# A change to a kernel

A Trainium2 kernel in raw Bass. Each change is traced through the code before it is run; then its result is given, and at the end why.

## The inputs

From the reference program:

~~~python
D_MODEL = 1024
BATCH = 1
SEQ = 512
DEPTH = 1
GRID_W = 64
CTX_LEN = 256
ATTN_HEADS = 4
ATTN_QK_DIM = 64
ATTN_V_DIM = 2 * ATTN_QK_DIM
ATTN_WIDTH = ATTN_HEADS * ATTN_V_DIM
QKV_WIDTH = 3 * ATTN_WIDTH
AXIS_DIM = ATTN_QK_DIM // 2
ROPE_THETA = 10000.0
Q_BLOCK = 128
POOL_WIDTH = D_MODEL - ATTN_WIDTH
POOL_WINDOWS = (2, 4, 8, 16)
N_POOL_GROUPS = len(POOL_WINDOWS)
POOL_GROUP = POOL_WIDTH // N_POOL_GROUPS
IN_WIDTH = QKV_WIDTH + POOL_WIDTH
N_EXPERTS = 64
TOP_K = 8
N_GROUPS = 8
TOPK_GROUPS = 4
EXPERT_DIM = 256
SHARED_DIM = 256
ROUTED_SCALE = 2.5
EXPERT_BLOCK = 256
EPS = 1e-6
kernel_name = "hybrid_diffattn_pool_moe_dit_layer"
_drawn_inputs = setup_inputs
def setup_inputs(seed: int = 0) -> dict:
    key = jax.random.key(seed)
    ks = jax.random.split(key, 32)
    f32 = jnp.float32
    L, D, E, F, FS = DEPTH, D_MODEL, N_EXPERTS, EXPERT_DIM, SHARED_DIM
    def nrm(k, shape, scale=1.0):
        return jax.random.normal(k, shape, f32) * scale
    def gain(k, shape, s=0.05):
        return 1.0 + s * jax.random.normal(k, shape, f32)
    return {
        "x": nrm(ks[0], (BATCH, SEQ, D)),
        "c": nrm(ks[1], (BATCH, D)),
        "ctx": nrm(ks[2], (BATCH, CTX_LEN, D)),
        "c_ctx": nrm(ks[3], (D,)),
        "w_ada": nrm(ks[4], (L, D, 6 * D), D ** -0.5),
        "b_ada": nrm(ks[5], (L, 6 * D), 0.01),
        "g_pre_mix": gain(ks[6], (L, D)),
        "g_post_mix": gain(ks[7], (L, D)),
        "g_pre_ffn": gain(ks[8], (L, D)),
        "g_post_ffn": gain(ks[9], (L, D)),
        "w_in": nrm(ks[10], (L, D, IN_WIDTH), D ** -0.5),
        "lambda_q1": nrm(ks[11], (L, ATTN_QK_DIM), 0.1),
        "lambda_k1": nrm(ks[12], (L, ATTN_QK_DIM), 0.1),
        "lambda_q2": nrm(ks[13], (L, ATTN_QK_DIM), 0.1),
        "lambda_k2": nrm(ks[14], (L, ATTN_QK_DIM), 0.1),
        "g_subln": gain(ks[15], (L, ATTN_V_DIM)),
        "w_pool": nrm(ks[16], (L, N_POOL_GROUPS, POOL_GROUP, POOL_GROUP), POOL_GROUP ** -0.5),
        "b_pool": nrm(ks[17], (L, POOL_WIDTH), 0.01),
        "pool_scale": gain(ks[18], (L, POOL_WIDTH), 0.1),
        "w_out": nrm(ks[19], (L, D, D), D ** -0.5),
        "w_router": nrm(ks[20], (L, D, E), D ** -0.5),
        "router_bias": nrm(ks[21], (L, E), 0.01),
        "w_e_gate": nrm(ks[22], (L, E, D, F), D ** -0.5),
        "w_e_up": nrm(ks[23], (L, E, D, F), D ** -0.5),
        "w_e_down": nrm(ks[24], (L, E, F, D), F ** -0.5),
        "w_sh_gate": nrm(ks[25], (L, D, FS), D ** -0.5),
        "w_sh_up": nrm(ks[26], (L, D, FS), D ** -0.5),
        "w_sh_down": nrm(ks[27], (L, FS, D), FS ** -0.5),
    }
def setup_inputs(seed=0):
    import zlib
    import numpy as np
    out = dict(_drawn_inputs(seed))
    spreads = {}
    factors = {}
    for name, (base, spread) in spreads.items():
        noise = np.random.default_rng([zlib.crc32(name.encode()), seed]).standard_normal(out[name].shape)
        drawn = base * np.exp(spread * noise) if base else spread * noise
        out[name] = __import__('jax').numpy.asarray(drawn.astype(out[name].dtype))
    for name, factor in factors.items():
        out[name] = (out[name] * factor).astype(out[name].dtype)
    return out
~~~

## The kernel

This version passes the check below. Parts that the changes do not touch are left out, as marked.

~~~python
from contextlib import ExitStack
import concourse.bass as bass
import numpy as np
from concourse import mybir
F32 = mybir.dt.float32
F32R = mybir.dt.float32r
I32 = mybir.dt.int32
U32 = mybir.dt.uint32
ALU = mybir.AluOpType
ACT = mybir.ActivationFunctionType
AX = mybir.AxisListType.X
P = 128
D = 1024
KD = D // P
T = 512
NT = T // P
# ... lines 17 to 21 left out
E = 64
TOPK = 8
F = 256
FJ = F // P
# ... lines 26 to 31 left out
FAR = 8192.0
NE = E + 1
SUB = 64
MAXB = 128
CW = KD * F
EW = 3 * CW
IOTA = 128
# ... lines 39 to 45 stand in the diff
C_IOTA = C_ONE + P
C_JLT = C_IOTA + IOTA
C_TOK = C_JLT + 64
C_U = C_TOK + NT
C_HALF = C_U + 1
# ... lines 51 to 55 left out
def constants():
# ... lines 57 to 71 left out
    for a in range(NT):
        c[:, C_TOK + a] = 2 * (a * P + p) - FAR
    c[:, C_U] = p
    c[:, C_HALF] = FAR + p // SUB
# ... lines 76 to 83 left out
    c[:, C_QUART] = 2 * FAR + p // 32
    return c, rope
def build(nc, a, hbuf, sums, out):
    with ExitStack() as ctx:
        def sb(name, shape, dt=F32):
            return ctx.enter_context(nc.sbuf_tensor(name, shape, dt))
        def sem(name):
            return ctx.enter_context(nc.semaphore(name))
        xres = sb("xres", [P, NT, D])
        cst = sb("cst", [P, NCONST])
        rows = sb("rows", [P, 4096])
        vec = sb("vec", [P, 192])
        lamtab = sb("lamtab", [P, 256])
        ntab = sb("ntab", [1, 1], I32)
        ltab = sb("ltab", [1, E], I32)
        slot_idx = sb("slot_idx", [P, 136], I32)
# ... lines 100 to 105 stand in the diff
                return first.enter_context(nc.sbuf_tensor(name, shape, dt))
            ring = sb1("ring", [P, 24576])
            actT = sb1("actT", [P, 6144])
            heads = sb1("heads", [P, 10240])
            rope = sb1("rope", [P, 2 * T])
        assert nc.sbuf_base == base
        with ExitStack() as second:
            def sb2(name, shape, dt=F32):
# ... lines 114 to 121 stand in the diff
            acc = sb3("acc", [P, 2, NT, D])
            fscr = sb3("fscr", [P, D])
        psum = ctx.enter_context(nc.psum_tensor("psum", [P, 4096], F32))
        pp = [psum[:, 1024 * i:1024 * i + 1024] for i in range(4)]
        lamv = lamtab[:, 0:256].rearrange("p (i n) -> p i n", i=4)
        tab = lamtab[0:1, 0:P + 16].bitcast(I32)
        ident = cst[:, C_ID:C_ID + P]
        ones = cst[:, C_ONE:C_ONE + P]
        w_in = ring[:, 8192:24576].rearrange("p (k n) -> p k n", k=KD)
        wa = [r.rearrange("p (k n) -> p k n", k=2)
              for r in (ring[:, 0:4096], ring[:, 4096:8192], heads[:, 0:4096], heads[:, 4096:8192])]
# ... lines 133 to 136 left out
        ctx_in = heads[:, 8192:10240].rearrange("p (c d) -> p c d", c=NC_)
        xn = rows[:, :].rearrange("p (b k q) -> p b k q", b=4, k=KD)
        hxT = actT[:, 0:4096].rearrange("p (k t) -> p k t", k=KD)
        hcT = actT[:, 4096:6144].rearrange("p (k t) -> p k t", k=KD)
        qT = heads[:, 0:2048].rearrange("p (h t) -> p h t", h=HEADS)
        kT = heads[:, 2048:5120].rearrange("p (h t) -> p h t", h=HEADS)
        pT = heads[:, 5120:7168].rearrange("p (g t) -> p g t", g=4)
        vv = heads[:, 7168:10240].rearrange("p (c n) -> p c n", c=NKEY)
# ... lines 145 to 154 left out
        y1 = ring[:, 20480:22528].rearrange("p (b n) -> p b n", b=2)
        hTt = [r.rearrange("p (k t) -> p k t", k=KD)
               for r in (rope[:, 0:1024], heads[:, 7168:8192], heads[:, 8192:9216], heads[:, 9216:10240])]
        oall = ring[:, 22528:24576].rearrange("p (t h n) -> p t h n", t=NT, h=HEADS)
        poolT = actT[:, 0:2048].rearrange("p (g t) -> p g t", g=4)
# ... lines 160 to 183 stand in the diff
        weq = heads[:, 3072:5120].rearrange("p (c k e) -> p c k e", c=NT, k=TOPK)
        slot_g = cst[:, C_TRI:C_TRI + 2 * 136].bitcast(I32)
# ... lines 186 to 192 stand in the diff
        sg = rows[:, 2048:2176]
        hmid = rows[:, 2304:2432]
        hTb = rows[:, 2560:2816].rearrange("p (b q) -> p b q", b=2)
        sc2 = vec[:, 0:16].rearrange("p (k s) -> p k s", s=2)
        c2 = vec[:, 16:32].rearrange("p (s k) -> p s k", s=2)
# ... lines 198 to 238 left out
        s_rb = sem("router_bias_loaded")
        s_wl = [sem(f"expert_loaded{i}") for i in range(NB)]
# ... lines 241 to 280 left out
        s_lg = sem("router_logits")
        s_lge = sem("router_exponentials")
        s_sel = sem("selection")
        s_e8 = sem("experts_in_order")
        s_wq = sem("scores_of_selected")
# ... lines 286 to 292 stand in the diff
        s_tab = sem("block_table")
        s_gi = sem("gather_indices_set")
        s_si = sem("scatter_indices_set")
        s_clr = sem("first_blocks_cleared")
        s_ab = sem("slot_onehots")
        s_tm = sem("slot_table_products")
        s_idx = sem("slot_table_kept")
        s_cgu = sem("gate_up_copied")
        s_cdn = sem("down_copied")
# ... lines 302 to 330 left out
        def _(sp):
            wada = kp(a["w_ada"][0], KD)
            sp.dma_start(ctx_in, a["ctx"].rearrange("b (c p) d -> p (b c) d", p=P)).then_inc(s_ctx, 16)
            sp.dma_start(xres[:], a["x"].rearrange("b (c p) d -> p (b c) d", p=P)).then_inc(s_x, 16)
            for i in range(4):
                sp.dma_start(wa[i], wada[:, 2 * i:2 * i + 2, 0:2 * D]).then_inc(s_wa[i], 16)
            win = kp(a["w_in"][0], KD)
            for i, c0 in enumerate((512, 0, 1536, 1024)):
                sp.dma_start(w_in[:, :, c0:c0 + 512], win[:, :, c0:c0 + 512]).then_inc(s_win[i], 16)
            sp.wait_ge(s_tp, NC_ + NT)
            sp.dma_start(wpool, a["w_pool"][0].rearrange("g c e -> c g e")).then_inc(s_wpool, 16)
            sp.wait_ge(s_pz, 1)
            sp.dma_start(part[0:1, :], a["b_ada"][0:1, 2 * D:6 * D]).then_inc(s_brow, 16)
            for k in range(KD):
                for i in range(2):
                    if k == 0:
                        sp.wait_ge(s_ad2, 1)
                    else:
                        sp.wait_ge(s_part[i], k)
                    sp.dma_start(wrow[i], wada[:, k, 2 * D + 2048 * i:2 * D + 2048 * i + 2048])\
                      .then_inc(s_wrow[i], 16)
            for i in range(2):
                sp.wait_ge(s_part[i], KD)
            for i, name in enumerate(("g_post_mix", "g_pre_ffn", "g_post_ffn")):
                sp.dma_start(grow[:, i, :], a[name].to_broadcast([P, D])).then_inc(s_grow, 16)
# ... lines 356 to 362 stand in the diff
                            a["w_sh_up"][0].rearrange("(p k) f -> p (k f)", k=KD),
                            a["w_sh_down"][0].rearrange("(j p) n -> p j n", j=FJ))
                else:
                    srcs = (a["w_e_gate"][0, n - 1].rearrange("(p k) f -> p (k f)", k=KD),
                            a["w_e_up"][0, n - 1].rearrange("(p k) f -> p (k f)", k=KD),
                            a["w_e_down"][0, n - 1].rearrange("(j p) n -> p j n", j=FJ))
                for s, src in enumerate(srcs):
                    o = (n % NB) * EW + s * CW
                    dst = wring[:, o:o + CW]
                    if s == 2:
                        dst = dst.rearrange("p (j n) -> p j n", j=FJ)
                    sp.dma_start(dst, src).then_inc(s_wl[n % NB], 16)
            def arrived(n):
                sp.wait_ge(s_wl[n % NB], 48 * (n // NB + 1))
                sp.sem_inc(s_w, 1)
            sp.wait_ge(s_zero, 1)
            sp.dma_start(sums[1].rearrange("(p r) (h n) -> p (r h) n", p=P, h=2),
                         zeros.rearrange("p (a n) -> p a n", a=1).to_broadcast([P, 2 * NT, 512]))\
              .then_inc(s_sum0, 16)
            sp.wait_ge(s_adr, 8)
            sp.wait_ge(s_adre, 8)
            load(0)
            sp.wait_ge(s_sum0, 16)
            arrived(0)
            for t in range(NT):
                sp.wait_ge(s_h, t + 1)
                sp.dma_start(hbuf[t * P:(t + 1) * P, :], y1[:, t % 2, :]).then_inc(s_hst[t % 2], 16)
            sp.wait_ge(s_hrs, NT)
            load(1)
            load(2)
            for i in range(2):
# ... lines 394 to 402 stand in the diff
                if n == NB:
                    sp.wait_ge(s_dn, NT)
                else:
                    if n == NB + 1:
                        sp.wait_ge(s_tab, 1)
                    sp.wait_ge(s_dn, sp.value_load(ltab[0:1, n - NB - 1:n - NB], min_val=NT + 2, max_val=MAXB + NT + 1))
                load(n)
            for n in range(NE - 2, NE):
                arrived(n)
            sp.wait_ge(s_routed, 1)
            for t in range(NT):
                for i in range(2):
                    sp.dma_start(acc[:, i, t, :], sums[i][t * P:(t + 1) * P, :]).then_inc(s_yin[t], 16)
            for t in range(NT):
                sp.wait_ge(s_fin, t + 1)
                sp.dma_start(out[0, t * P:(t + 1) * P, :], acc[:, 0, t, :]).then_inc(s_out, 16)
            sp.wait_ge(s_out, 16 * NT)
        @block.gpsimd
        def _(pool):
# ... lines 422 to 426 left out
            for i, name in enumerate(("lambda_q1", "lambda_k1", "lambda_q2", "lambda_k2")):
                pool.dma_start(lamv[:, i, :], a[name].to_broadcast([P, 64])).then_inc(s_small, 16)
# ... lines 429 to 431 left out
            for k in range(KD):
# ... lines 433 to 435 left out
                pool.tensor_tensor(part[:, 2048:], part[:, 2048:], wrow[1], ALU.add).then_inc(s_part[1], 1)
# ... lines 437 to 439 left out
            srows = [x.rearrange("t (h n) -> (t h) n", h=2) for x in sums]
            def gather(b, q, set_by):
                pool.wait_ge(s_gi, set_by)
                pool.sem_inc(s_pgo, 1)
                for s in range(2):
                    pool.indirect_dma_start(xg[:, q, 256 * s:256 * s + 256], None, hrows,
                                            bass.IndirectOffsetOnAxis(gidx[:, q, s:s + 1].bitcast(U32), 0),
                                            bounds_check=4 * T - 1, oob_is_err=False).then_inc(s_gt[q], 16)
            def scatter(b, q, first=False):
                pool.wait_ge(s_si, 1 if first else b + 3)
                pool.sem_inc(s_pgo, 1)
                pool.indirect_dma_start(srows[q], bass.IndirectOffsetOnAxis(sidx[:, q:q + 1].bitcast(U32), 0),
                                        ysb[:, q, :], None, bounds_check=2 * T - 1, oob_is_err=False,
                                        compute_op=ALU.add).then_inc(s_scat[q], 16)
            pool.wait_ge(s_poolout, 4)
            pool.memset(xg[:], 0.0).then_inc(s_clr, 1)
            def score_of_selected(t):
                pool.wait_ge(s_e8, t + 1)
                pool.tensor_tensor(weq[:, t], weq[:, t], sct[:, t:t + 1, :].to_broadcast([P, TOPK, E]), ALU.mult)\
                    .then_inc(s_wq, 1)
            for t in range(NT):
                score_of_selected(t)
            pool.wait_ge(s_htp, NT)
# ... lines 463 to 477 stand in the diff
                    gather(i + (q + 3), 1 - q, i + (q + 3))
                    scatter(i + (q - 1), 1 - q)
            pairs = (nb + 1) // 2
            scatter(pairs * 2 - 1, 1)
            n_even = pool.snap(pairs * 16 + 16)
            n_odd = pool.snap(pairs * 16 + 32)
            pool.wait_ge(s_scat[0], n_even)
            pool.wait_ge(s_scat[1], n_odd)
            n_g0 = pool.snap(pairs * 32 + 64)
            n_g1 = pool.snap(pairs * 32 + 32)
            pool.wait_ge(s_gt[0], n_g0)
            pool.wait_ge(s_gt[1], n_g1)
            pool.sem_inc(s_routed, 1)
        @block.scalar
        def _(act):
            order = [0]
            def then(ins):
                order[0] += 1
                ins.then_inc(s_ca, 1)
                act.wait_ge(s_ca, order[0])
# ... lines 498 to 501 left out
            act.dma_start(bcol, a["b_ada"][0, 0:2 * D].rearrange("(r p k) -> p r k", r=2, k=KD)).then_inc(s_gb, 16)
            act.wait_ge(s_c, 32)
            act.activation(sc2.rearrange("p k s -> p s k"), c2, ACT.Silu).then_inc(s_silc, 1)
            for t in range(NC_ + NT):
# ... lines 506 to 510 left out
                then(act.activation(actT[:, 0:D], src, ACT.Square, accum_out=ssq[:, t:t + 1]))
            act.wait_ge(s_cst, 16)
            act.activation(rstd, ssq, ACT.Sqrt, scale=1.0 / D, bias=cst[:, C_EPS:C_EPS + 1]).then_inc(s_sq, 1)
            def keep_turned(t):
                act.wait_ge(s_tp, t + 1)
                dst = hcT[:, :, t * P:(t + 1) * P] if t < NC_ else hxT[:, :, (t - NC_) * P:(t - NC_ + 1) * P]
                act.copy(dst, pp[t % 2][:, :].rearrange("p (k t) -> p k t", k=KD)).then_inc(s_tev, 1)
# ... lines 518 to 520 left out
            for n in (2, 3):
                last = act.copy(ada2[:, 512 * n:512 * n + 512], pp[2][32 * n:32 * n + 2, 0:512])
# ... lines 523 to 527 left out
            act.sem_inc(s_sq, 1)
            for n in range(22):
                bank = pp[(n % 4) // 2][:, 512 * (n % 2):512 * (n % 2) + 512]
                act.wait_ge(s_ip, n + 1)
                if n < 4:
                    act.copy(kT[:, n, 0:CTX], bank[:, 0:CTX]).then_inc(s_ipe, 1)
                elif n < 12:
                    if n >= 6:
                        act.wait_ge(s_rope, n - 5)
                    act.copy(raw[:, n % 2, :], bank).then_inc(s_ipe, 1)
                elif n < 16:
                    act.copy(pT[:, n - 12, :], bank).then_inc(s_ipe, 1)
                else:
                    act.copy(vv[:, n - 16, :], bank).then_inc(s_ipe, 1)
# ... lines 542 to 553 left out
            def keep_probabilities(u):
# ... lines 555 to 557 left out
                act.copy(aT[:, u % 2].rearrange("p (b c) q -> p b (c q)", b=2),
# ... lines 559 to 589 left out
            def y_rms(t):
                act.wait_ge(s_y, t + 1)
                then(act.activation(junk, pp[t % 2], ACT.Square, accum_out=yssq[:, t:t + 1]))
                act.activation(yrst[:, t:t + 1], yssq[:, t:t + 1], ACT.Sqrt, scale=1.0 / D,
                               bias=cst[:, C_EPS:C_EPS + 1]).then_inc(s_yrs, 1)
            def h_rms(t):
                act.wait_ge(s_x1, t + 1)
                then(act.activation(junk, xres[:, t, :], ACT.Square, accum_out=hssq[:, t:t + 1]))
                act.activation(hrst[:, t:t + 1], hssq[:, t:t + 1], ACT.Sqrt, scale=1.0 / D,
                               bias=cst[:, C_EPS:C_EPS + 1]).then_inc(s_hrs, 1)
            def keep_h_turned(t):
                act.wait_ge(s_htp, t + 1)
                act.copy(hTt[t], pp[3].rearrange("p (k t) -> p k t", k=KD)).then_inc(s_hte0, 1)
            def logit_exponentials(t):
                act.wait_ge(s_lg, t + 1)
                act.activation(rt[:, 0, t * E:(t + 1) * E], pp[3][:, 0:E], ACT.Exp, scale=-1.0).then_inc(s_lge, 1)
# ... lines 606 to 611 left out
                act.activation(sg_sh, pp[2][:, 512 * (n % 2):512 * (n % 2) + F], ACT.Silu).then_inc(s_sil, 1)
            def shared_keep(n):
                act.wait_ge(s_ht, n + 1)
                if n >= 2:
                    act.wait_ge(s_dn, n - 1)
# ... lines 617 to 625 stand in the diff
                if c == 1:
                    act.wait_ge(s_wkr, 2)
                if c >= 2:
                    act.wait_ge(s_tm, c - 1)
                for k in range(TOPK):
                    last = act.activation(pick[c % 2][:, k, :], cst[:, C_LO:C_LO + P], ACT.Abs,
                                          bias=nslo[:, c * TOPK + k:c * TOPK + k + 1], scale=1.0)
# ... lines 633 to 644 stand in the diff
            def scatter_index(b, q):
                act.copy(sidx[:, q:q + 1], slot_idx[:, bass.ds(b + 1, 1)]).then_inc(s_si, 1)
            keep_heads_turned(0)
            keep_heads_turned(1)
            y_rms(0)
# ... lines 650 to 686 left out
            pick_rows(3)
            shared_silu(3)
            shared_rows(2)
            shared_keep(3)
            shared_rows(3)
# ... lines 692 to 699 stand in the diff
                act.wait_ge(s_scat[q], scattered)
                act.copy(ysb[:, q, :], pp[0][:, 512 * q:512 * q + 512]).then_inc(s_yev, 1)
            with act.Fori(0, nb, 2) as i:
                for q in range(2):
                    act.wait_ge(s_gu, i + (q + NT + 1))
                    act.activation(sg, pp[2][:, 512 * q:512 * q + P], ACT.Silu).then_inc(s_sil, 1)
# ... lines 706 to 712 stand in the diff
            for t in range(NT):
                act.wait_ge(s_comb, t + 1)
                then(act.activation(fscr[:], acc[:, 0, t, :], ACT.Square, accum_out=fssq[:, t:t + 1]))
                act.activation(frst[:, t:t + 1], fssq[:, t:t + 1], ACT.Sqrt, scale=1.0 / D,
                               bias=cst[:, C_EPS:C_EPS + 1]).then_inc(s_frs, 1)
        @block.tensor
        def _(pe):
# ... lines 720 to 729 left out
            def turn(t):
# ... lines 731 to 733 left out
                for k in range(KD):
                    turned = pe.transpose(pp[t % 2][:, k * P:(k + 1) * P], xn[:, t % 4, k, :], ident)
# ... lines 736 to 744 left out
            for r in range(2):
                pe.wait_ge(s_ad2d if r == 0 else s_ad2e, 1)
                row = ada2[:, r * D:(r + 1) * D].rearrange("s (q k) -> s k q", k=KD)
                for k in range(KD):
                    last = pe.transpose(pp[3][:, (r * KD + k) * 2:(r * KD + k) * 2 + 2], row[:, k, :], ident[0:2, 0:2])
# ... lines 750 to 803 left out
            def turn_probabilities(u):
# ... lines 805 to 807 left out
                for c in (3, 4, 5, 0, 1, 2):
# ... lines 809 to 811 left out
                    last = pe.transpose(pp[3][:, o0:o0 + P], e12[u % 3][:, 0, c * P:(c + 1) * P], ident)
# ... lines 813 to 825 left out
            def turn_heads(t):
# ... lines 827 to 831 left out
                for h in range(HEADS):
                    o0 = 512 * (t % 2) + h * P
                    last = pe.transpose(pp[2][:, o0:o0 + P], oall[:, t, h, :], ident)
# ... lines 835 to 843 left out
            def turn_h(t):
# ... lines 845 to 849 left out
                for k in range(KD):
                    last = pe.transpose(pp[3][:, k * P:(k + 1) * P],
                                        y1[:, t % 2, k:D:KD], ident)
                last.then_inc(s_htp, 1)
            def logits(t):
# ... lines 855 to 857 left out
                for k in range(KD):
                    last = pe.matmul(pp[3][:, 0:E], hTt[t][:, k, :], w_r[:, k, :], start=(k == 0), stop=(k == KD - 1))
                last.then_inc(s_lg, 1)
# ... lines 861 to 895 left out
            def ranks():
                pe.wait_ge(s_sel, NT)
                o = pp[3][:, 0:(NT + 1) * E].rearrange("p (c e) -> p c e", c=NT + 1)
                before = cst[:, C_TRI:C_TRI + P]
                def later(c):
                    return selt[:, c:c + 1, :].to_broadcast([P, NT - c, E])
                pe.matmul(o[:, 0, :], before, selt[:, 0, :], start=True, stop=True)
                pe.matmul(o[:, 1:, :], ones, later(0), start=True, stop=False)
                pe.matmul(o[:, 1:NT, :], before, selt[:, 1:, :], start=False, stop=False)
# ... lines 905 to 907 left out
            def table_rows():
                pe.wait_ge(s_bt, 1)
                pe.matmul(pp[3][0:1, 512:512 + P], btab[:, 0:1], ident, start=True, stop=True).then_inc(s_btr, 1)
            def slot_table(c):
                pe.wait_ge(s_ab, c + 1)
                pe.wait_ge(s_pick, c + 1)
                for k in range(TOPK):
                    last = pe.matmul(pp[3][:, 0:2 * MAXB], pick[c % 2][:, k, :],
                                     place2[c % 2][:, k].rearrange("p v b -> p (v b)"),
                                     start=(c == 0 and k == 0), stop=(c == NT - 1 and k == TOPK - 1))
                last.then_inc(s_tm, 1)
            def quarters():
                pe.wait_ge(s_raw, 1)
                for s in range(2):
                    for c in range(4):
                        last = pe.matmul(pp[2][32 * c:32 * c + 32, MAXB * s:MAXB * s + MAXB],
                                         cst[:, C_ID + 32 * s:C_ID + 32 * s + 32], vraw, start=True, stop=True)
                last.then_inc(s_sel2, 1)
            def shared_gate_up(n, ks):
# ... lines 927 to 932 left out
                w = wring[:, 0:2 * CW].rearrange("p (s k f) -> p s k f", s=2, k=KD)
                for k in ks:
                    last = pe.matmul(o, hTt[n][:, k, :], w[:, :, k, :], start=(k == 0), stop=(k == KD - 1))
                if ks[-1] == KD - 1:
                    last.then_inc(s_gu, 1)
            def shared_hidden(n):
# ... lines 939 to 941 left out
                for j in range(FJ):
                    last = pe.transpose(pp[1][:, 512 + j * P:512 + (j + 1) * P], hmid_sh[:, j * P:(j + 1) * P], ident)
                last.then_inc(s_ht, 1)
            def shared_down(n):
# ... lines 946 to 951 left out
                w = wring[:, 2 * CW:3 * CW].rearrange("p (j n) -> p j n", j=FJ)
                for m in range(2):
                    for j in range(FJ):
                        last = pe.matmul(o[:, 512 * m:512 * m + 512], hT_sh[:, n % 2, j, :],
                                         w[:, j, 512 * m:512 * m + 512], start=(j == 0), stop=(j == FJ - 1))
                last.then_inc(s_dn, 1)
            def weights_of(b):
                e = pe.value_load(tab[0:1, bass.ds(b + 1, 1)], min_val=0, max_val=E - 1)
                return e, pe.snap(((e + 1) % NB) * EW)
            def gate_up(q, w0):
                w = wring[:, bass.ds(w0, 2 * CW)].rearrange("p (u k f) -> p u k f", u=2, k=KD)
# ... lines 963 to 966 left out
                                         xT[:, q, k, :], cur_g[:, q, :, k, :] if g else w[:, :, k, 0:P],
                                         start=(k == 0), stop=(k == KD - 1))
                last.then_inc(s_gu, 1)
            def down(q, w0):
                for j in range(FJ):
# ... lines 972 to 978 stand in the diff
                pe.transpose(pp[3][:, 512 * q:512 * q + P], hmid, ident).then_inc(s_ht, 1)
            shared_gate_up(0, range(KD))
            shared_gate_up(1, range(0, 2))
            turn_h(3)
            shared_gate_up(1, range(2, 4))
# ... lines 984 to 997 left out
            shared_gate_up(3, range(0, 4))
            slot_table(3)
            shared_gate_up(3, range(4, 6))
            quarters()
            shared_gate_up(3, range(6, KD))
# ... lines 1003 to 1009 stand in the diff
            with pe.Fori(0, nb, 2) as i:
                for q in range(2):
                    before = w0 if q else weights_of(i - 1)[1]
                    e, w0 = weights_of(i + q)
                    pe.wait_ge(s_hm, i + (q + NT))
# ... lines 1015 to 1018 left out
                    gate_up(q, w0)
                    pe.wait_ge(s_hte, i + (q + NT))
                    pe.wait_ge(s_yev, i + (q + NT))
                    pe.wait_ge(s_cdn, i + (q + 1))
                    down(1 - q, before)
            pairs = (nb + 1) // 2
            n_down = pe.snap(pairs * 2 + NT)
            pe.wait_ge(s_hm, n_down)
# ... lines 1027 to 1033 stand in the diff
        def _(dve):
            order = [0]
            def then(ins):
                order[0] += 1
                ins.then_inc(s_cd, 1)
                dve.wait_ge(s_cd, order[0])
# ... lines 1040 to 1048 left out
            for i in range(2):
                then(dve.tensor_tensor_reduce(lamv[:, 2 * i, :], lamv[:, 2 * i, :], lamv[:, 2 * i + 1, :], 1.0, 0.0,
                                              ALU.mult, ALU.add, dots[:, i:i + 1]))
# ... lines 1052 to 1057 left out
            for r in range(2):
                then(dve.tensor_tensor(modc[:, r], pp[3][:, r * 16:r * 16 + 16].rearrange("p (k s) -> p k s", s=2),
                                       bcol[:, r, :].rearrange("p (k s) -> p k s", s=1).to_broadcast([P, KD, 2]),
                                       ALU.add))
            then(dve.scalar_tensor_tensor(modc[:, 1], modc[:, 1], 1.0,
                                          gcol.rearrange("p (k s) -> p k s", s=1).to_broadcast([P, KD, 2]),
                                          ALU.add, ALU.mult))
            dve.wait_ge(s_tev, NC_ + NT)
            for s, x in ((1, hcT), (0, hxT)):
                for k in range(KD):
                    dve.tensor_scalar(x[:, k, :], x[:, k, :], modc[:, 1, k, s:s + 1], modc[:, 0, k, s:s + 1],
                                      ALU.mult, ALU.add).then_inc(s_mod, 1)
# ... lines 1070 to 1072 left out
            def add_half_row(k):
# ... lines 1074 to 1078 left out
                dve.scalar_tensor_tensor(part[:, 0:2048], wrow[0], sc2[:, k, 0:1], part[:, 0:2048],
                                         ALU.mult, ALU.add).then_inc(s_part[0], 1)
            for n in range(4, 12):
# ... lines 1082 to 1088 left out
                then(dve.tensor_tensor(dst, dst, swp, ALU.add))
                dve.sem_inc(s_rope, 1)
                if n % 2:
                    add_half_row((n - 5) // 2)
            for g, w in enumerate(WINDOWS):
# ... lines 1094 to 1098 left out
                then(dve.tensor_tensor(nxt[:, 1:], cur[:, :TP - 1], cur[:, 1:], ALU.add))
                m = 1
                while m < w // 2:
                    cur, nxt = nxt, cur
                    lo, hi = 2 * m, TP - 2 * m + 1
                    then(dve.tensor_tensor(nxt[:, lo:hi], cur[:, lo - m:hi - m], cur[:, lo + m:hi + m], ALU.add))
# ... lines 1105 to 1110 left out
                dve.sem_inc(s_pd, 1)
                add_half_row(4 + g)
            for g in range(4):
                dve.wait_ge(s_pm, g + 1)
                dve.tensor_scalar(poolT[:, g, :], pp[g // 2][:, 512 * (g % 2):512 * (g % 2) + 512],
                                  bpool[:, g:g + 1], pscale[:, g:g + 1], ALU.add, ALU.mult).then_inc(s_poolout, 1)
            dve.wait_ge(s_grow, 48)
            for cc in range(8):
# ... lines 1119 to 1124 left out
                elif r == 2:
                    last = dve.scalar_tensor_tensor(dst, src, 1.0, grow[:, 1, c0:c0 + 512], ALU.add, ALU.mult)
# ... lines 1127 to 1132 left out
            then(dve.tensor_scalar(gsub8, gsub, 1.0 - LAM_INIT, None, ALU.mult))
            ex, bi, msk, tmp, inc = (rt[:, i, :].rearrange("p (c e) -> p c e", c=NT) for i in range(5))
            def route(t):
                dve.wait_ge(s_lge, t + 1)
                if t == 0:
# ... lines 1138 to 1144 stand in the diff
                top = m8[:, 0:64].rearrange("p (n s) -> p n s", s=8)
                gs, place, keep, gone = (tnb[:, 8 * i:8 * i + 8] for i in range(4))
                then(dve.tensor_tensor(gs.rearrange("p (n s) -> p n s", s=1), top[:, :, 0:1], top[:, :, 1:2], ALU.add))
                gj = gs.rearrange("p (a j) -> p a j", a=1).to_broadcast([P, 8, 8])
                gi = gs.rearrange("p (i a) -> p i a", a=1).to_broadcast([P, 8, 8])
# ... lines 1150 to 1154 left out
                then(dve.tensor_tensor(x, x, y, ALU.add))
                then(dve.tensor_reduce(place, x, AX, ALU.add))
                then(dve.tensor_scalar(keep, place, 4.0, None, ALU.is_lt))
                b3 = bi[:, t, :].rearrange("p (g j) -> p g j", g=8)
                def spread(v):
                    return v.rearrange("p (g a) -> p g a", a=1).to_broadcast([P, 8, 8])
                dve.tensor_tensor(b3, b3, spread(keep), ALU.mult)
                then(dve.tensor_scalar(gone, keep, 1.0, 1e30, ALU.subtract, ALU.mult))
                then(dve.tensor_tensor(b3, b3, spread(gone), ALU.add))
                then(dve.max(m8[:, 64:72], bi[:, t, :]))
                then(dve.match_replace(out=msk[:, t, :], in_to_replace=m8[:, 64:72], in_values=bi[:, t, :],
                                       imm_value=3e38))
                then(dve.tensor_scalar(selt[:, t, :], msk[:, t, :], 2e38, None, ALU.is_ge))
                dve.sem_inc(s_sel, 1)
                then(dve.tensor_tensor(msk[:, t, :], selt[:, t, :], cst[:, C_LO:C_LO + E], ALU.mult))
                then(dve.max(e8[:, t * TOPK:(t + 1) * TOPK], msk[:, t, :]))
                dve.tensor_tensor(weq[:, t], msk[:, t:t + 1, :].to_broadcast([P, TOPK, E]),
                                  e8[:, t * TOPK:(t + 1) * TOPK].rearrange("p (k a) -> p k a", a=1)
                                  .to_broadcast([P, TOPK, E]), ALU.is_equal).then_inc(s_e8, 1)
# ... lines 1174 to 1180 left out
            def difference(u):
# ... lines 1182 to 1185 left out
                dve.scalar_tensor_tensor(e[:, 0, :], e[:, 1, :], ratio[:, u:u + 1], e[:, 0, :],
                                         ALU.mult, ALU.add).then_inc(s_a, 1)
            def normalise_heads(t):
                dve.tensor_tensor(oall[:, t], oall[:, t],
                                  orst[:, t * HEADS:(t + 1) * HEADS].rearrange("p (h a) -> p h a", a=1)
                                  .to_broadcast([P, HEADS, P]), ALU.mult).then_inc(s_on, 1)
            def mix_into_x(t):
# ... lines 1193 to 1199 left out
                dve.sem_inc(s_yk, 1)
                dve.tensor_tensor(xres[:, t, :], xres[:, t, :], y, ALU.add).then_inc(s_x1, 1)
            def expert_input(t):
# ... lines 1203 to 1206 left out
                dve.tensor_tensor(h, h, arow[:, 1], ALU.add).then_inc(s_h, 1)
# ... lines 1208 to 1213 left out
            then(dve.memset(slot_w[:], 2 * FAR))
# ... lines 1215 to 1238 left out
            shared_mid(0)
            route(3)
            shared_mid(1)
            def weights_of_selected(t0, t1):
                dve.wait_ge(s_wq, t1)
# ... lines 1244 to 1250 stand in the diff
            then(dve.tensor_scalar(nblk, cnt, MAGIC, 1.0, ALU.subtract, ALU.max))
            then(dve.tensor_tensor_scan(cum, ones[:, 0:E], nblk, 0.0, ALU.mult, ALU.add))
            dve.tensor_scalar(done, cum, cst[:, C_U:C_U + 1], None, ALU.is_le)
            then(dve.tensor_tensor(own, cum, nblk, ALU.subtract))
            then(dve.scalar_tensor_tensor(posm, own.rearrange("p (a e) -> p a e", a=1).to_broadcast([P, NT, E]),
                                          float(SUB), pp[3][:, 0:NT * E].rearrange("p (c e) -> p c e", c=NT),
                                          ALU.mult, ALU.add))
            then(dve.scalar_tensor_tensor(posm, posm, 1.0, selt, ALU.add, ALU.mult))
            for c in range(NT):
                last = dve.max(p8[:, c * TOPK:(c + 1) * TOPK], posm[:, c, :])
            then(last)
            then(dve.tensor_scalar(sblk, p8, -(SUB / 2 + 0.5), 1.0 / SUB, ALU.add, ALU.mult))
            then(dve.tensor_scalar(sblk, sblk, MAGIC, None, ALU.add))
            then(dve.tensor_scalar(sblk, sblk, MAGIC, None, ALU.subtract))
            dve.scalar_tensor_tensor(nslo, sblk, float(SUB), p8, ALU.mult, ALU.subtract).then_inc(s_slo, 1)
            weights_of_selected(NT - 1, NT)
            then(dve.tensor_reduce(btab[:, 0:1], done, AX, ALU.add))
            dve.tensor_scalar(btab[:, 0:1], btab[:, 0:1], float(E - 1), None, ALU.min).then_inc(s_bt, 1)
            dve.wait_ge(s_wkr, 2)
            then(dve.tensor_reduce(rsum, wk.rearrange("p (c k) -> p c k", c=NT), AX, ALU.add))
            then(dve.reciprocal(rsum, rsum))
            w4 = wk.rearrange("p (c k) -> p c k", c=NT)
            then(dve.scalar_tensor_tensor(w4, w4, ROUTED_SCALE, rsum.rearrange("p (c a) -> p c a", a=1)
                                          .to_broadcast([P, NT, TOPK]), ALU.mult, ALU.mult))
            def block_table():
                then(dve.tensor_scalar(ltab[0:1, :], cum[0:1, :], float(NT + 1), None, ALU.add))
                then(dve.tensor_copy(ntab[0:1, 0:1], cum[0:1, E - 1:E]))
                dve.wait_ge(s_btr, 1)
                dve.tensor_scalar(tab[0:1, 0:1], ones[0:1, 0:1], 0.0, None, ALU.mult)
                then(dve.tensor_scalar(tab[0:1, P + 1:P + 16], ones[0:1, 0:15], float(E - 1), None, ALU.mult))
                then(dve.tensor_copy(tab[0:1, 1:P + 1], pp[3][0:1, 512:512 + P]))
                dve.sem_inc(s_tab, 1)
            def onehots(c):
                if c >= 2:
                    dve.wait_ge(s_tm, c - 1)
                def col(v, n):
                    return v[:, c * TOPK:(c + 1) * TOPK].rearrange("p (k a) -> p k a", a=1).to_broadcast([P, TOPK, n])
                def row(c0, n):
                    return cst[:, c0:c0 + n].rearrange("p (a n) -> p a n", a=1).to_broadcast([P, TOPK, n])
                b = place2[c % 2]
                then(dve.tensor_tensor(b[:, :, 1, :], row(C_IOTA, MAXB), col(sblk, MAXB), ALU.is_equal))
                then(dve.tensor_scalar(b[:, :, 0, :], b[:, :, 1, :], cst[:, C_TOK + c:C_TOK + c + 1], None, ALU.mult))
                dve.tensor_tensor(b[:, :, 1, :], b[:, :, 1, :], col(wk, MAXB), ALU.mult).then_inc(s_ab, 1)
# ... lines 1294 to 1299 left out
            dve.wait_ge(s_tm, NT)
            dve.tensor_copy(vraw, pp[3][:, 0:MAXB]).then_inc(s_raw, 1)
            dve.tensor_scalar(slot_idx[:, 1:1 + MAXB], pp[3][:, 0:MAXB], cst[:, C_HALF:C_HALF + 1], None, ALU.add)
            then(dve.tensor_copy(slot_w[:, 0:MAXB], pp[3][:, MAXB:2 * MAXB]))
            dve.sem_inc(s_idx, 1)
            dve.wait_ge(s_sel2, 1)
# ... lines 1306 to 1312 stand in the diff
            def copy_gate_up(b, q):
                e = dve.value_load(tab[0:1, bass.ds(b + 1, 1)], min_val=0, max_val=E - 1)
# ... lines 1315 to 1320 stand in the diff
                dve.transpose(xT[:, q].rearrange("p k (s r) -> p s k r", s=2),
                              xg[:, q, :].rearrange("p (s r k) -> p s k r", s=2, k=KD)).then_inc(s_xte, 1)
            copy_gate_up(0, 0)
            shared_mid(3)
            dve.wait_ge(s_clr, 1)
            turn_block(0, 32)
            nb = dve.value_load(ntab[0:1, 0:1], min_val=E, max_val=MAXB - 1)
            with dve.Fori(0, nb, 2) as i:
                for q in range(2):
# ... lines 1330 to 1333 left out
                    dve.scalar_tensor_tensor(hmid, sg, slot_w[:, bass.ds(i + q, 1)],
# ... lines 1335 to 1338 left out
            def add_sums(t):
                dve.wait_ge(s_yin[t], 32)
                dve.tensor_tensor(acc[:, 0, t, :], acc[:, 0, t, :], acc[:, 1, t, :], ALU.add).then_inc(s_comb, 1)
            def finish(t):
# ... lines 1343 to 1346 left out
                dve.tensor_tensor(y, y, xres[:, t, :], ALU.add).then_inc(s_fin, 1)
# ... lines 1348 to 1352 left out
_INS = ["x", "c", "ctx", "c_ctx", "w_ada", "b_ada", "g_pre_mix", "g_post_mix", "g_pre_ffn", "g_post_ffn", "w_in",
        "lambda_q1", "lambda_k1", "lambda_q2", "lambda_k2", "g_subln", "w_pool", "b_pool", "pool_scale", "w_out",
        "w_router", "router_bias", "w_e_gate", "w_e_up", "w_e_down", "w_sh_gate", "w_sh_up", "w_sh_down"]
def kernel(**inputs):
# ... lines 1357 to 1367 left out
    out = nc.dram_tensor("out_y", (1, T, D), F32, kind="ExternalOutput").ap()
    hbuf = nc.dram_tensor("h_rows", (T, D), F32, kind="Internal").ap()
    sums = [nc.dram_tensor(f"expert_sums{i}", (T, D), F32, kind="Internal").ap() for i in range(2)]
    build(nc, aps, hbuf, sums, out)
    r = run(nc, [arrays], core_ids=[0])
    return r.results[0]["out_y"]
~~~

## The check

Each version is built for the chip and then run in the instruction-level simulator with its race detector on. The run must end, and the outputs must be finite and agree with the reference within bounds. A version can fail by a data race, a semaphore race, a deadlock, NaN or inf, wrong values, a read of memory that it has not written, or a refusal by the build. The simulator fills memory that was never written with NaN and refuses most reads of bytes that still belong to an earlier tile. The race detector takes semaphore waits and drains, with what follows from them, as order. Queue order serves between TensorE's matmuls and transposes, except in the row-tile case below; on another engine it does not order a compute instruction's write after an earlier compute instruction's read, whatever the distance. It also counts as data races, when nothing orders them, two engines on one PSUM bank and 32-partition quadrant, reads included; two matmuls from different row tiles of one tiling mode into one bank and quadrant; and two Pool instructions in which different Q7 cores both read or both write the same 16 partitions, the cores being counted from each operand's start partition. A wait on an engine's compute instruction covers its earlier compute instructions. Most reads of SBUF or PSUM bytes last written under another tensor's name are refused, padding included.

## Change 1, to the kernel above

~~~diff
--- before.py
+++ after.py
@@ -39,7 +39,7 @@
 MAGIC = 12582912.0
 PAD = 8
 TP = T + 2 * PAD
-NB = 5
+NB = 6
 C_ID = 0
 C_TRI = C_ID + P
 C_ONE = C_TRI + P
@@ -100,6 +100,9 @@
         gidx = sb("gidx", [P, 2, 2], I32)
         sidx = sb("sidx", [P, 2], I32)
         slot_w = sb("slot_w", [P, 136])
+        xg = sb("xg", [P, 2, D // 2])
+        brow = sb("brow", [P, E])
+        counts = sb("counts", [P, 5, E])
         base = nc.sbuf_base
         with ExitStack() as first:
             def sb1(name, shape, dt=F32):
@@ -114,8 +117,7 @@
                 return second.enter_context(nc.sbuf_tensor(name, shape, dt))
             wring = sb2("wring", [P, NB * EW])
             cur_g = sb2("cur_g", [P, 2, 2, KD, P])
-            cur_d = sb2("cur_d", [P, 2, FJ, D // 2])
-            xg = sb2("xg", [P, 2, D // 2])
+            cur_d = sb2("cur_d", [P, FJ, D // 2])
         with ExitStack() as third:
             def sb3(name, shape, dt=F32):
                 return third.enter_context(nc.sbuf_tensor(name, shape, dt))
@@ -160,24 +162,24 @@
         headT = actT[:, 2048:3072].rearrange("p (b h q) -> p b h q", b=2, h=HEADS)
         arow = rows[:, :].rearrange("p (r n) -> p r n", r=4)
         w_r = actT[:, 3072:3584].rearrange("p (k e) -> p k e", k=KD)
-        sct = actT[:, 3584:3840].rearrange("p (c e) -> p c e", c=NT)
-        selt = actT[:, 3840:4096].rearrange("p (c e) -> p c e", c=NT)
-        m8 = actT[:, 4096:4352]
-        brow = actT[:, 4352:4416]
-        tnb = actT[:, 4416:4672]
-        rt = actT[:, 4672:5952].rearrange("p (s n) -> p s n", s=5)
+        kept = heads[:, 6144:7168]
+        sct = kept[:, 0:256].rearrange("p (c e) -> p c e", c=NT)
+        selt = kept[:, 256:512].rearrange("p (c e) -> p c e", c=NT)
+        rt = heads[:, 0:1280].rearrange("p (s n) -> p s n", s=5)
+        m8 = heads[:, 1280:1536]
+        tnb = heads[:, 1536:1792]
         lsum = actT[:, 5952:5984].rearrange("p (u s) -> p u s", s=2)
         rl = actT[:, 5984:6016].rearrange("p (u s) -> p u s", s=2)
         ratio = actT[:, 6016:6032]
         nmx = actT[:, 6032:6036].rearrange("p (b s) -> p b s", b=2)
         mx = actT[:, 6104:6108].rearrange("p (b s) -> p b s", b=2)
         gsub8 = actT[:, 6038:6039]
-        wk = actT[:, 6040:6072]
-        e8 = actT[:, 6072:6104]
-        posm = actT[:, 256:512].rearrange("p (c e) -> p c e", c=NT)
-        p8 = actT[:, 512:544]
-        sblk = actT[:, 576:608]
-        nslo = actT[:, 608:640]
+        wk = kept[:, 864:896]
+        e8 = kept[:, 896:928]
+        posm = kept[:, 512:768].rearrange("p (c e) -> p c e", c=NT)
+        p8 = kept[:, 768:800]
+        sblk = kept[:, 800:832]
+        nslo = kept[:, 832:864]
         pick = [heads[:, 3072 * i:3072 * i + 1024].rearrange("p (k q) -> p k q", k=TOPK) for i in range(2)]
         place2 = [heads[:, 3072 * i + 1024:3072 * i + 3072].rearrange("p (k v b) -> p k v b", k=TOPK, v=2)
                   for i in range(2)]
@@ -186,7 +188,8 @@
         vraw = rows[:, 1024:1024 + MAXB]
         xT = rows[:, 0:1024].rearrange("p (b k q) -> p b k q", b=2, k=KD)
         ysb = rows[:, 1024:2048].rearrange("p (b n) -> p b n", b=2)
-        ysh = [h.rearrange("p k t -> p (k t)") for h in hTt]
+        ysh = [hTt[i].rearrange("p k t -> p (k t)") for i in range(NT - 1)]
+        ysh.append(cur_d[:].rearrange("p j n -> p (j n)"))
         sg_sh = rows[:, 2048:2304]
         hmid_sh = rows[:, 2304:2560]
         hT_sh = rows[:, 2560:3072].rearrange("p (b j q) -> p b j q", b=2, j=FJ)
@@ -286,7 +289,7 @@
         s_wkr = sem("weights_summed")
         s_slo = sem("places_in_block")
         s_pick = sem("place_onehots")
-        s_sh_st = sem("shared_rows_stored")
+        s_sh_st = [sem(f"shared_rows_stored{i}") for i in range(NT)]
         s_rk = sem("ranks")
         s_bt = sem("block_columns")
         s_btr = sem("block_rows")
@@ -356,7 +359,7 @@
             sp.wait_ge(s_ip, 22)
             sp.dma_start(w_out, a["w_out"][0].rearrange("(j p) n -> p j n", p=P)).then_inc(s_wout, 16)
             sp.dma_start(w_r, kp(a["w_router"][0], KD)).then_inc(s_wr, 16)
-            sp.dma_start(brow, a["router_bias"].to_broadcast([P, E])).then_inc(s_rb, 16)
+            sp.dma_start(brow[:], a["router_bias"].to_broadcast([P, E])).then_inc(s_rb, 16)
             def load(n):
                 if n == 0:
                     srcs = (a["w_sh_gate"][0].rearrange("(p k) f -> p (k f)", k=KD),
@@ -394,9 +397,13 @@
                 sp.wait_ge(s_hst[i], 16 * NT // 2)
             sp.wait_ge(s_htp, NT)
             load(3)
+            sp.wait_ge(s_lg, NT)
+            load(4)
+            for n in range(1, 3):
+                arrived(n)
             sp.wait_ge(s_tm, NT)
-            load(4)
-            for n in range(1, NB - 2):
+            load(5)
+            for n in range(3, NB - 2):
                 arrived(n)
             for n in range(NB, NE):
                 arrived(n - 2)
@@ -463,15 +470,15 @@
             for i in range(2):
                 pool.wait_ge(s_hst[i], 16 * NT // 2)
             pool.wait_ge(s_tm, NT)
-            pool.memset(cur_d[:, 1], 0.0).then_inc(s_clr, 1)
-            pool.wait_ge(s_clr, 2)
+            pool.wait_ge(s_clr, 1)
             for q in range(2):
                 gather(q, q, 1)
             pool.wait_ge(s_sum0, 16)
             for q in range(2):
                 scatter(-1, q, True)
             gather(2, 0, 2)
-            pool.wait_ge(s_sh_st, 16 * NT)
+            for t in range(NT):
+                pool.wait_ge(s_sh_st[t], 16)
             nb = pool.value_load(ntab[0:1, 0:1], min_val=E, max_val=MAXB - 1)
             with pool.Fori(0, nb, 2) as i:
                 for q in range(2):
@@ -617,9 +624,11 @@
                 act.copy(hT_sh[:, n % 2], pp[1][:, 512:512 + F].rearrange("p (j q) -> p j q", j=FJ)).then_inc(s_hte, 1)
             def shared_rows(n):
                 act.wait_ge(s_dn, n + 1)
+                if n == NT - 1:
+                    act.wait_ge(s_sh_st[0], 16)
                 act.copy(ysh[n], pp[3 if n == 2 else 0]).then_inc(s_yev, 1)
                 act.wait_ge(s_yev, n + 1)
-                act.dma_start(sums[0][n * P:(n + 1) * P, :], ysh[n]).then_inc(s_sh_st, 16)
+                act.dma_start(sums[0][n * P:(n + 1) * P, :], ysh[n]).then_inc(s_sh_st[n], 16)
             def pick_rows(c):
                 if c == 0:
                     act.wait_ge(s_slo, 1)
@@ -633,12 +642,13 @@
                 then(last)
                 act.activation(pick[c % 2], pick[c % 2], ACT.Relu, bias=cst[:, C_ONE:C_ONE + 1], scale=-1.0)\
                    .then_inc(s_pick, 1)
-            def copy_down(b, q):
+            def copy_down(b):
                 e = act.value_load(tab[0:1, bass.ds(b + 1, 1)], min_val=0, max_val=E - 1)
                 act.wait_ge(s_w, e + 2)
                 w0 = act.snap(((e + 1) % NB) * EW + 2 * CW)
                 w = wring[:, bass.ds(w0, CW)].rearrange("p (j n) -> p j n", j=FJ)
-                act.copy(cur_d[:, q], w[:, :, D // 2:]).then_inc(s_cdn, 1)
+                act.wait_ge(s_sh_st[NT - 1], 16)
+                act.copy(cur_d[:], w[:, :, D // 2:]).then_inc(s_cdn, 1)
             def gather_index(b, q):
                 act.wait_ge(s_xte, b - 1)
                 act.copy(gidx[:, q, :], slot_g[:, bass.ds((b + 1) * 2, 2)]).then_inc(s_gi, 1)
@@ -692,8 +702,7 @@
             act.wait_ge(s_idx, 2)
             gather_index(2, 0)
             act.wait_ge(s_tab, 1)
-            act.wait_ge(s_tm, NT)
-            copy_down(0, 0)
+            act.sem_inc(s_cdn, 1)
             nb = act.value_load(ntab[0:1, 0:1], min_val=E, max_val=MAXB - 1)
             def keep_y(n, q, scattered):
                 act.wait_ge(s_dn, n)
@@ -706,7 +715,7 @@
                     gather_index(i + (q + 3), 1 - q)
                     keep_y(i + (q + NT + 1), 1 - q, i * 8 + 16)
                     scatter_index(i + (q - 1), 1 - q)
-                    copy_down(i + (q + 1), 1 - q)
+                    copy_down(i + q)
             pairs = (nb + 1) // 2
             keep_y(pairs * 2 + (NT + 1), 1, pairs * 16 + 16)
             scatter_index(pairs * 2 - 1, 1)
@@ -972,7 +981,7 @@
                     for g in range(2):
                         last = pe.matmul(pp[0][SUB * g:SUB * g + SUB, 512 * q:512 * q + 512],
                                          hTb[:, q, SUB * j:SUB * j + SUB],
-                                         cur_d[:, q, j, :] if g else wring[:, bass.ds(w0 + (2 * CW + j * D), 512)],
+                                         cur_d[:, j, :] if g else wring[:, bass.ds(w0 + (2 * CW + j * D), 512)],
                                          start=(j == 0), stop=(j == FJ - 1))
                 last.then_inc(s_dn, 1)
             def turn_hidden(q):
@@ -1003,7 +1012,6 @@
             shared_down(2)
             shared_hidden(3)
             shared_down(3)
-            pe.wait_ge(s_clr, 2)
             pe.wait_ge(s_tab, 1)
             nb = pe.value_load(ntab[0:1, 0:1], min_val=E, max_val=MAXB - 1)
             pe.wait_ge(s_yev, NT - 1)
@@ -1027,7 +1035,7 @@
             turn_hidden(1)
             pe.wait_ge(s_hte, n_down)
             pe.wait_ge(s_yev, n_down)
-            n_copied = pe.snap(pairs * 2)
+            n_copied = pe.snap(pairs * 2 + 1)
             pe.wait_ge(s_cdn, n_copied)
             down(1, weights_of(pairs * 2 - 1)[1])
         @block.vector
@@ -1138,7 +1146,7 @@
                     dve.wait_ge(s_rb, 16)
                 then(dve.tensor_scalar(tmp[:, t, :], ex[:, t, :], 1.0, None, ALU.add))
                 then(dve.reciprocal(sct[:, t, :], tmp[:, t, :]))
-                then(dve.tensor_tensor(bi[:, t, :], sct[:, t, :], brow, ALU.add))
+                then(dve.tensor_tensor(bi[:, t, :], sct[:, t, :], brow[:], ALU.add))
                 for g in range(8):
                     last = dve.max(m8[:, g * 8:g * 8 + 8], bi[:, t, g * 8:g * 8 + 8])
                 then(last)
@@ -1244,7 +1252,7 @@
                 dve.tensor_reduce(wk[:, t0 * TOPK:t1 * TOPK], weq[:, t0:t1].rearrange("p c k e -> p (c k) e"), AX,
                                   ALU.add).then_inc(s_wkr, 1)
             weights_of_selected(0, NT - 1)
-            nblk, cum, cnt, own, done = (actT[:, 640 + 80 * i:640 + 80 * i + E] for i in range(5))
+            nblk, cum, cnt, own, done = (counts[:, i, :] for i in range(5))
             dve.wait_ge(s_rk, 1)
             then(dve.tensor_scalar(cnt, pp[3][:, NT * E:(NT + 1) * E], SUB / 2 - 0.5, 1.0 / SUB, ALU.add, ALU.mult))
             then(dve.tensor_scalar(cnt, cnt, MAGIC, None, ALU.add))
@@ -1306,7 +1314,7 @@
             tok = pp[2][:, 0:2 * MAXB].rearrange("p (s b) -> p b s", s=2)
             dve.tensor_scalar(gidx[:], tok[:, 0:2, :], 2.0, cst[:, C_QUART:C_QUART + 1], ALU.mult, ALU.add)\
                .then_inc(s_gi, 1)
-            dve.tensor_scalar(slot_g[:, 2 + 2 * MAXB:2 * 136], vraw[:, 0:14], 0.0, 4 * FAR, ALU.mult, ALU.add)
+            dve.tensor_scalar(slot_g[:, 2 + 2 * MAXB:2 * 136], ident[:, 0:14], 0.0, 4 * FAR, ALU.mult, ALU.add)
             then(dve.tensor_scalar(slot_g[:, 2:2 + 2 * MAXB].rearrange("p (b s) -> p b s", s=2), tok, 2.0,
                                    cst[:, C_QUART:C_QUART + 1], ALU.mult, ALU.add))
             dve.sem_inc(s_idx, 1)
@@ -1315,6 +1323,7 @@
                 dve.wait_ge(s_w, e + 2)
                 w0 = dve.snap(((e + 1) % NB) * EW)
                 w = wring[:, bass.ds(w0, 2 * CW)].rearrange("p (u k f) -> p u k f", u=2, k=KD)
+                dve.wait_ge(s_sh_st[1 + q], 16)
                 dve.tensor_copy(cur_g[:, q], w[:, :, :, P:]).then_inc(s_cgu, 1)
             def turn_block(q, gathered):
                 dve.wait_ge(s_gt[q], gathered)
~~~

### Trace

1. The hunks in order.
   - NB goes from 5 to 6.
   - xg, brow and counts become persistent tensors placed before `base`. xg leaves the second stack and cur_d loses its q dimension.
   - sct, selt, posm, p8, sblk, nslo, wk and e8 move to `kept` = heads[6144:7168]. rt, m8 and tnb move to heads[0:1792].
   - ysh[3] becomes cur_d, and s_sh_st becomes four semaphores.
   - SP issues load(4) after s_lg and load(5) after s_tm.
   - Pool loses the cur_d memset and waits on four s_sh_st semaphores.
   - ACT's shared_rows(3) waits s_sh_st[0]. copy_down uses one buffer and moves one block later, and a bare `act.sem_inc(s_cdn, 1)` is added.
   - PE reads cur_d[:, j, :], loses its s_clr wait, and its last s_cdn count grows by 1.
   - DVE uses brow[:] and counts, reads ident in place of vraw, and waits s_sh_st[1 + q] in copy_gate_up.

2. Overlay in floats. CW = 2048, EW = 6144. First stack: ring 0:24576, actT 24576:30720, heads 30720:40960, rope 40960:41984. Second stack: wring 0:36864, cur_g 36864:40960, cur_d 40960:41984. Both end at 41984. So slot 4 is actT, slot 5 is heads[0:6144], cur_g[:,0] is heads[6144:8192], cur_g[:,1] is heads[8192:10240], and cur_d is rope exactly.

3. Does it fit? Without cst the tensors before `base` are 4096+4096+192+256+1+64+136+4+2+136+1024+64+320 = 10391 floats. With 41984 that is 52375 floats, 209500 bytes. The Trainium skill's SBUF page gives about 208 KiB usable, about 212,800 bytes, leaving about 3,300 bytes, or about 830 floats, for cst. Printed constants run to C_HALF = 581; then C_LO needs 128 and C_QUART and C_EPS one each, about 712. Padding the three tiny tensors costs under 100 bytes. The rest of NCONST is left out; about 100 floats of room remain. Nothing printed exceeds the limit.

4. Are heads[0:1792] free when ACT writes rt[:, 0]? That is qT, read by the score matmuls together with kT. weq = heads[3072:5120] already lay on kT and is written in route(0), so attention is over by then, and ACT's `act.wait_ge(s_lg, t + 1)` covers earlier PE reads. Other users of that range in left-out lines cannot be seen. Next owners: pick[0] is written by ACT after `act.wait_ge(s_slo, 1)`, a DVE increment after all of route. place2[0] is written by DVE, whose self-waits precede it. Closed for the printed lines.

5. Is `kept` free at route(0)? It is pT groups 2 and 3. Pool's memset of xg used these very bytes after s_poolout 4, so nothing later lived there. DVE's pool reads are ordered through s_pd and s_pm. Its end is copy_gate_up(0,0), which writes heads[6144:8192]. Readers: PE selt (s_rk), Pool sct (s_wq), ACT nslo (s_pick 4, waited by PE before s_tm), DVE sblk and wk (s_ab, likewise before s_tm). `dve.wait_ge(s_tm, NT)` closes all of them.

6. cur_g[:,0] also covers hTt[1] and ysh[1]. `dve.wait_ge(s_sh_st[1 + q], 16)` with q = 0 waits for the ysh[1] store, issued after s_dn 2, hence after PE's reads of hTt[1]. cur_g[:,1] covers hTt[2], ysh[2] and hTt[3]. s_sh_st[2] covers the first two, and shared_mid(3) precedes the loop and depends on shared_gate_up(3), covering hTt[3]. Could the new wait lock? Store 1 is issued before ACT's shared_rows(2), which needs only shared_down(2), not shared_mid(3). DVE then goes on to shared_mid(3). No cycle appears in the printed order.

7. SP: load(4) overwrites actT after `sp.wait_ge(s_lg, NT)`. w_r is last read by logits(3). headT and poolT feed y, upstream of it, and so do gsub8, ratio, lsum. All the other router names have left actT, and counts and brow have their own storage. Whether a left-out alias remains in actT cannot be seen. load(5) covers pick, place2 and weq. After s_tm NT, PE's reads are done, and so are the ACT and DVE accesses it waited for.

8. Arrival order: arrived(0), then 1 and 2, then range(3, 4) gives 3. The loop n = 6..64 gives 4..62, then 63 and 64. s_w reaches 65, matching e + 2 at e = 63. n = 6 reuses slot 0 after s_dn 4. n = 7 reuses slot 1 (expert 0) under ltab[0], and n = 64 uses ltab[57] for expert 57, n = 58, slot 4. All match. Thresholds 48*(n//6 + 1) follow the slot count.

9. cur_d through the shared rows. rope holds hTt[0], then ysh[0]. shared_rows(3) waits s_dn 4 and s_sh_st[0] ≥ 16, then writes the bytes as cur_d, and the DMA reads them as cur_d. The name check is met. Each store has its own semaphore.

10. First loop trip, b = 0. PE waits s_yev 4 (shared_rows(3) written) and s_cdn 1 (the bare increment), then runs the dummy down(-1) on finite cur_d data. Is the removed zero needed? The other half of that same output already multiplied real slot 1 weights, so zero cur_d never made block -1 zero. Its scatter uses slot_idx column 0, set in left-out lines and not touched. s_dn becomes 5. ACT's keep_y(5) waits for it, then copy_down(0) waits s_sh_st[3] and overwrites cur_d, giving s_cdn 2.

11. Middle trip b = 9: PE needs s_cdn 10. copy_down(8) gives 8 + 2 = 10. down(8) gives s_dn 14, and ACT's keep_y(14) precedes copy_down(9). One buffer therefore suffices. Last: down(2*pairs - 1) waits 2*pairs + 1, which copy_down(2*pairs - 1) gives. Can the bare increment race with a copy's? copy_down(0) follows s_dn 5, which follows PE's wait on s_cdn 1, so the two are ordered. ACT trip b needs gate_up(b), which PE issues before its s_cdn wait, so no cycle.

12. Weight reuse: SP overwrites a slot only after s_dn of the expert's last block, and that down waited for copy_down of that block. The later copy stays inside this.

13. Pool and the s_clr waits: the memset of xg increments to 1, and Pool and DVE both wait 1. PE's removed wait protected only the cur_d memset. xg is never overlaid now, and gathers follow `pool.wait_ge(s_clr, 1)`. Splitting s_sh_st keeps all four waits before real scatters into sums[0].

14. slot_g tail: columns 258:272 are 14 wide. ident[:, 0:14] is finite, times 0 plus 4*FAR, the same value. It reads cst 0:14 and writes past 128, so there is no overlap. counts slices are [P, 64], SBUF operands on DVE, legal as before. brow is written and read under its own name behind s_rb.

15. End: acc and fscr cover floats 0:9216, slots 0 and 1. SP has waited all arrivals and s_routed, downstream of all downs.

16. No fault was found in the printed lines. The riskiest new access is copy_down overwriting the single cur_d while PE may still read block b - 1; `act.wait_ge(s_dn, n)` in keep_y closes it. Leftover risk is the unseen NCONST and unseen aliases in actT or heads[0:1792]. The forecast is that the version passes.

Verdict before the run: it passes the check (chance of passing: 80 in 100).

### Result

The version passed the check.

## Why change 1 passed

A near version read memory that it had not written, or went out of bounds:

~~~text
RuntimeError: Attempt to read data for sbuf tensor cur_d (id: 26) accessed memory that's potentially conflicting with
  - rope (line 109, 
~~~

From that version to this one:

~~~diff
--- before.py
+++ after.py
@@ -189,5 +189,6 @@
         xT = rows[:, 0:1024].rearrange("p (b k q) -> p b k q", b=2, k=KD)
         ysb = rows[:, 1024:2048].rearrange("p (b n) -> p b n", b=2)
-        ysh = [hTt[i].rearrange("p k t -> p (k t)") for i in (0, 1, 2, 0)]
+        ysh = [hTt[i].rearrange("p k t -> p (k t)") for i in range(NT - 1)]
+        ysh.append(cur_d[:].rearrange("p j n -> p (j n)"))
         sg_sh = rows[:, 2048:2304]
         hmid_sh = rows[:, 2304:2560]
~~~

The riskiest point is the first `down`. Before the loop ACT now does `act.sem_inc(s_cdn, 1)` in place of `copy_down(0, 0)`, and the Pool memset of `cur_d` is gone. The first trip waits `s_cdn` 1 and `s_yev` 4, then runs `down(1, before)` with `before` from block -1, which reads `cur_d[:, j, :]`. `copy_down(0)` comes only after `act.wait_ge(s_dn, 5)`, an increment made by that same `down`. So something else must have written those bytes under the name `cur_d`. `ysh.append(cur_d[:].rearrange(...))` provides it: `shared_rows(3)` fills all 1024 floats as `cur_d`, and its `s_yev` increment is the fourth.

The near version differs only in the fourth `ysh`. With indices `(0, 1, 2, 0)` the last shared rows went into `hTt[0]`, a view of `rope` on the same bytes. The data was finite and ordered, but last written as `rope`. The message names exactly `cur_d` against `rope`; the reader is likely that first `down`. The deciding rule is the check's: most reads of bytes last written under another tensor's name are refused, this one among them.

The kernel before the change was protected by `pool.memset(cur_d[:, 1], 0.0)` with PE's `pe.wait_ge(s_clr, 2)`, and by `copy_down(0, 0)`. Later trips hold because `keep_y` waits on `s_dn` before each copy into the single buffer.

On a chip. No chip run of this version is shown, and a pass in the simulator leaves that open.

The trace in hindsight. The forecast was right. Steps 9 and 10 decided it: `cur_d` is written under its own name by `shared_rows(3)`, and the first `down` waits `s_yev` 4. Step 9 applied the name check to the store DMA, and step 10 called the data finite without saying that the PE read needs that name too. Recounted: 10391 and 52375 floats, about 830 floats left for `cst`, arrivals 4 to 62 in the loop, `s_cdn` 10 and `s_dn` 14 at block 9. Steps 3, 4 and 7 left NCONST and aliases in left-out lines open; the pass settles that the build found space and the simulator met no conflict.

To carry over. When a change removes the memset or first copy of an overlaid buffer, find the first read, a dummy trip included, and check that an ordered write under that same tensor name covers its bytes. Most reads of finite data left there by another name's write are still refused by this check.
